# A change to a kernel

A Trainium2 kernel in raw Bass. Each change is traced through the code before it is run; then its result is given, and at the end why.

## The inputs

From the reference program:

~~~python
D_MODEL = 1024
BATCH = 1
SEQ = 1024
DEPTH = 2
GRID_W = 64
CTX_LEN = 256
N_EVEN = (DEPTH + 1) // 2
N_ODD = DEPTH // 2
EPS = 1e-6
CHUNK = 128
A_WIDTH = D_MODEL // 2
A_GROUPS = 4
A_GROUP_W = A_WIDTH // A_GROUPS
B_WIDTH = D_MODEL // 2
B_CH = 16
B_GROUPS = B_WIDTH // B_CH
B_STATE = 64
EVEN_IN = 3 * A_WIDTH + 2 * B_WIDTH
EVEN_MIX = A_WIDTH + B_WIDTH
HEAD_DIM = 128
N_Q = D_MODEL // HEAD_DIM
N_KV = 2
Q_PER_KV = N_Q // N_KV
C_WIDTH = N_Q * HEAD_DIM
KV_WIDTH = N_KV * HEAD_DIM
ODD_IN = 2 * C_WIDTH + 2 * KV_WIDTH
Q_BLOCK = 128
ROPE_THETA = 10000.0
ROPE_PAIRS = HEAD_DIM // 4
kernel_name = "hybrid_gmlp_s5_gqa_prefix_trunk"
~~~

The reference program's inputs, by name, type and shape:

~~~text
x: float32 [1, 1024, 1024]
c: float32 [1, 1024]
ctx: float32 [1, 256, 1024]
c_ctx: float32 [1024]
norm_g: float32 [2, 1024]
w_mod: float32 [2, 1024, 3072]
b_mod: float32 [2, 3072]
we_in: float32 [1, 1024, 2560]
we_out: float32 [1, 1024, 1024]
gm_v_g: float32 [1, 512]
gm_w_s: float32 [1, 4, 128, 128]
gm_b_s: float32 [1, 4, 128]
s5_lam_re: float32 [1, 2, 32, 64]
s5_lam_im: float32 [1, 2, 32, 64]
s5_log_dt: float32 [1, 2, 32]
s5_b_re: float32 [1, 2, 32, 64, 16]
s5_b_im: float32 [1, 2, 32, 64, 16]
s5_c_re: float32 [1, 2, 32, 16, 64]
s5_c_im: float32 [1, 2, 32, 16, 64]
s5_d: float32 [1, 512]
s5_w_glu: float32 [1, 512, 512]
s5_b_glu: float32 [1, 512]
wo_in: float32 [1, 1024, 2560]
wo_out: float32 [1, 1024, 1024]
q_norm_g: float32 [1, 128]
k_norm_g: float32 [1, 128]
final_g: float32 [1024]
~~~

## The kernel

This version passes the check below. Parts that the changes do not touch are left out, as marked.

~~~python
import math
from contextlib import ExitStack
import numpy as np
from concourse import mybir
F32 = mybir.dt.float32
F32R = mybir.dt.float32r
I32 = mybir.dt.int32
ACT = mybir.ActivationFunctionType
ALU = mybir.AluOpType
AX = mybir.AxisListType
P = 128
D = 1024
KT = D // P
NCTX, SEQ = 256, 1024
TOK = NCTX + SEQ
CT, LT = NCTX // P, SEQ // P
TT = CT + LT
EPS = 1e-6
# ... lines 19 to 21 left out
G = 32
HC = 16
NS = 64
NCH = TOK // CH
# ... lines 26 to 32 left out
QC = 256
# ... lines 34 to 40 stand in the diff
        def sb(name, n, dt=F32):
            return es.enter_context(nc.sbuf_tensor(name, [P, n], dt))
        def sem(name):
            return es.enter_context(nc.semaphore(name))
# ... lines 45 to 51 left out
        def region(name, n, *layouts):
            got = []
            for i, parts in enumerate(layouts):
                with ExitStack() as own:
                    at = 0
                    for part, offset, words in parts:
                        if offset > at:
                            own.enter_context(nc.sbuf_tensor(f"{name}_skip{i}_{at}", [P, offset - at], F32))
                        got.append(own.enter_context(nc.sbuf_tensor(part, [P, words], F32R))[:, :])
                        at = offset + words
            return [sb(name, n)] + got
        RA, a_hi, ot_hi_a, p_lo, p_hi = region("region_a", 10240, [("a_hi", 0, 10240)],
                                               [("ot_hi_a", 0, 5120), ("p_lo", 5120, 2560), ("p_hi", 7680, 2560)])
        RB, b_lo, ones_r, nm, KTh, KTl, Vl = region(
            "region_b", 10240, [("b_lo", 0, 10240)], [("ones_r", 1152, P), ("neg_max", 1280, 1024), ("k_t_hi", 5120, 2560), ("k_t_lo", 7680, 2560)],
            [("v_lo", 2560, 2560)])
        RC, c_lo, Vh, ot_hi_c = region("region_c", 10240, [("c_lo", 0, 10240)], [("v_hi", 0, 2560), ("ot_hi_c", 6144, 3072)])
        RD, OTl, qTh, qTl = region("region_d", (NCH + 1) * 2 * G, [("ot_lo", 0, 8192), ("q_t_hi", 8192, 1024), ("q_t_lo", 9216, 1024)])
# ... lines 70 to 74 left out
        small = sb("small", 336)
        L8 = sb("lam8", P)
        rt = sb("rec_tmp", P)
        mrow = sb("mod_row", P)
        ps = es.enter_context(nc.psum_tensor("ps", [P, 8, 512], F32))
# ... lines 80 to 94 left out
        modc = [sm(48).rearrange("p (b c) -> p b c", c=2) for _ in range(2)]
        hA = [sm(16).rearrange("p (k c) -> p k c", c=2) for _ in range(2)]
        ssq, msq, rstd = sm(10), sm(10), sm(10)
        smax = sm(8).rearrange("p (i h) -> p i h", i=2)
        rinv = sm(HPK)
        epsc, onec = sm(1), sm(1)
# ... lines 101 to 107 stand in the diff
        hT0 = RB[:, :].rearrange("p (k t) -> p k t", t=TOK)
# ... lines 109 to 140 left out
        OTh = [(ot_hi_a[:, D * t:D * t + D] if t < 5 else ot_hi_c[:, D * (t - 5):D * (t - 4)]).rearrange("p (h q) -> p h q", q=P)
# ... lines 142 to 147 stand in the diff
        xstg = [ring[:, 2 * SLOT + 1280 * i:2 * SLOT + 1280 * i + 1280].rearrange("p (s n) -> p s n", n=NCH) for i in (0, 1, 2, 0)]
        BB = RD[:, 1024:2048].rearrange("p (r g h) -> p r g h", r=2, h=HC)
        Cx = RD[:, 2048:3072].rearrange("p (r g h) -> p r g h", r=2, h=HC)
# ... lines 151 to 173 left out
        (dt, xe, kf, rr, ex, mg, s_, c_, r2, odd, sg, sn, cn, lr, li, fr, fi, t1, t2, t3, den, msk, t4, th) = s5t
        even, sin_sign, cos_sign = ex, msk, t4
        param_ops = []
        ki, kj = shc(G).bitcast(I32), shc(G).bitcast(I32)
# ... lines 178 to 186 left out
        fgb = shared[:, 1024:2048]
        qjunk = shared[:, 2304:2560]
        qss, qms, qrs = (shared[:, 2048 + 84 * i:2132 + 84 * i] for i in range(3))
        s_ld_const, s_ld_par, s_ld_b, s_ld_v, s_ld_ws, s_ld_bs = (
            sem("ld_const"), sem("ld_par"), sem("ld_b"), sem("ld_v"), sem("ld_ws"), sem("ld_bs"))
        s_ld_d, s_ld_gain, s_ld_fin, s_stored, s_w_hi, s_w_lo = (
            sem("ld_d"), sem("ld_gain"), sem("ld_fin"), sem("stored"), sem("w_hi"), sem("w_lo"))
        s_mod_ev, s_rt0, s_rs0, s_xna, s_mod_row = (
            sem("mod_ev"), sem("rt0"), sem("rs0"), sem("xna"), sem("mod_row"))
        s_x1 = [sem(f"x1_{i}") for i in range(4)]
        s_gate_out, s_gate_in = ([sem(f"{n}{i}") for i in range(2)] for n in ("gate_out", "gate_in"))
        s_mix_hi, s_sq1, s_rt1, s_xn1, s_h1_tr = (
            sem("mix_hi"), sem("sq1"), sem("rt1"), sem("xn1"), sem("h1_tr"))
        s_h1_hi, s_h1_t, s_h1_lo, s_a_oh, s_a_ol = (
            sem("h1_hi"), sem("h1_t"), sem("h1_lo"), sem("a_oh"), sem("a_ol"))
        s_chain, s_ld_cols, s_consts, s_par_ok, s_cond_ok = (
# ... lines 203 to 210 stand in the diff
            sem("cop_out"), sem("k_mm"), sem("k_ev"), sem("kt_out"), sem("mod_tr"))
        s_h_hi, s_xs_mm, s_xs_ev, s_h_lod, s_ws_tr, s_ws_ev = (
            sem("h_hi"), sem("xs_mm"), sem("xs_ev"), sem("h_lod"), sem("ws_tr"), sem("ws_ev"))
# ... lines 214 to 238 left out
        s_u_in, s_u_in3, s_gb_in, s_y_in, s_y_in3, s_k_dd, s_ga_half, s_pchain, s_trig = (
            sem("u_in"), sem("u_in3"), sem("gb_in"), sem("y_in"), sem("y_in3"), sem("k_dd"), sem("ga_half"), sem("pchain"), sem("trig"))
        ld_x = [sem(f"ld_x{i}") for i in range(5)]
        w_in = [sem(f"w_in{i}") for i in range(NSLOT)]
# ... lines 243 to 249 stand in the diff
        splits = front + [("out0", q) for q in range(4)] + [("kv", q) for q in range(2)]
# ... lines 251 to 255 left out
        before = {u: ([None] + [w for w in uses[:i] if place[w][0] == place[u][0]])[-1] for i, u in enumerate(uses)}
# ... lines 257 to 274 left out
        def slot_raw(u):
            return slot(u)[:, 0:SLOT // 2].rearrange("p (k n) -> p k n", n=QC)
# ... lines 277 to 288 stand in the diff
        def f_bank(j):
# ... lines 290 to 303 left out
        def _(sp):
# ... lines 305 to 332 left out
            def token_loads(dst, name):
                sp.dma_start(dst[:, 0:CT, :], ctx_in[0].rearrange("(t p) f -> p t f", p=P)).then_inc(name[0], 16)
                for t in range(0, LT, 2):
# ... lines 336 to 350 stand in the diff
            sp.wait_ge(s_par_ok, 1)
            sp.dma_start(wsraw, gm_w_s[0].rearrange("g p q -> p g q")).then_inc(s_ld_ws, 16)
# ... lines 353 to 422 left out
            for i in range(2 * LT):
                if i >= 2:
                    sp.wait_ge(s_a_gr, i - 1)
                sp.dma_start(gbuf[:, i % 2], gate_d[i // 2, i % 2].rearrange("p h q -> p (h q)")).then_inc(s_gate_in[i % 2], 16)
                if i == 0:
                    sp.wait_ge(s_q_ok, 4 * LT)
                    sp.wait_ge(s_gt_ev, 6)
                    sp.dma_start(fgb, final_g.rearrange("(o f) -> o f", o=1).broadcast_to([P, D])).then_inc(s_ld_fin, 16)
            sp.wait_ge(s_a_o, 2 * LT)
            for q in range(4):
                sp.wait_ge(s_x1[q], 16)
# ... lines 434 to 440 left out
        def _(pool):
            g = nc.gpsimd
            n = [0]
            def step(ins):
                n[0] += 1
                ins.then_inc(s_pchain, 1)
                pool.wait_ge(s_pchain, n[0])
            def tt(o, a, b, op):
                step(g.tensor_tensor(o, a, b, op))
            def ts(o, a, s1, op1, s2=None, op2=ALU.bypass):
# ... lines 451 to 456 stand in the diff
                tt(c_, c_, r2, ALU.mult)
# ... lines 458 to 502 left out
            def weights_rest(u):
                pool.wait_ge(s_w_hi, splits.index(u) + 1)
                wh, wl = slot_parts(u)
                g.tensor_tensor(wl, slot_raw(u), wh.bitcast(F32), ALU.subtract).then_inc(s_w_lo, 1)
# ... lines 507 to 548 left out
        def _(act):
            a = nc.scalar
            def copy(o, i):
                return a.activation(o, i, ACT.Copy)
            act.dma_start(ident[:], ident_in).then_inc(s_ld_const, 16)
# ... lines 554 to 561 stand in the diff
                    act.wait_ge(done, t)
                a.activation(junk, Xt, ACT.Square, accum_out=ssq[:, t:t + 1]).then_inc(done, 1)
            def weights_round(u):
                act.wait_ge(w_in[place[u][0]], 16 * (place[u][1] + 1))
                copy(slot_parts(u)[0], slot_raw(u)).then_inc(s_w_hi, 1)
            def mod_row(m):
                act.wait_ge(s_mod_mm, m + 1)
                if m:
                    act.wait_ge(s_mod_tr, m)
                copy(mrow[:], ps[:, 6, 0:P]).then_inc(s_mod_row, 1)
# ... lines 572 to 591 left out
            def between_tiles(work):
                for kind, i in work:
# ... lines 594 to 606 left out
                    if kind == "vg":
                        act.wait_ge(s_vn_ok, 1)
                        for t in range(i, i + 5):
# ... lines 610 to 657 stand in the diff
                between_tiles(after_v.get(t, ()))
# ... lines 659 to 750 left out
            for j in range(12):
                act.wait_ge(s_glu_mm, j + 1)
                nt = NCH * SCH[j % 3][1]
                a.activation(ps[:, j % 4, 0:nt], ps[:, j % 4, 0:nt], ACT.Sigmoid,
                             bias=bglu[:, j // 3:j // 3 + 1]).then_inc(s_glu_sg, 1)
# ... lines 756 to 758 left out
# ... lines 759 to 765 stand in the diff
                    a.activation(xn[t], x1[:, t], ACT.Copy, scale=rstd[:, t:t + 1]).then_inc(s_xna, 1)
            for q, (t0, nt) in enumerate(CHUNKS):
                for t in range(t0 // P, (t0 + nt) // P):
# ... lines 769 to 773 left out
                    squares(x1[:, t], xjunk, t, s_sq1)
                act.wait_ge(s_sq1, (t0 + nt) // P)
                cols = slice(t0 // P, (t0 + nt) // P)
                a.activation(rstd[:, cols], ssq[:, cols], ACT.Sqrt, bias=epsc, scale=1.0 / D).then_inc(s_rt1, 1)
                if q:
                    x1_norms(q, (4 * q - 1, 4 * q + 1))
            h1_evac(2)
            def head_squares(bank, c0, nh, seen):
# ... lines 782 to 864 left out
        def _(dve):
            v = nc.vector
            n = [0]
            def step(ins):
                n[0] += 1
                ins.then_inc(s_chain, 1)
                dve.wait_ge(s_chain, n[0])
            def tt(o, a, b, op):
                step(v.tensor_tensor(o, a, b, op))
            def ts(o, a, s1, op1, s2=None, op2=ALU.bypass):
                step(v.tensor_scalar(o, a, s1, s2, op1, op2))
            def cp(o, a):
                step(v.tensor_copy(o, a))
# ... lines 878 to 883 left out
            def row_rstd(c):
                ts(msq[:, c], ssq[:, c], 1.0 / D, ALU.mult, EPS, ALU.add)
                refined(ssq[:, c], msq[:, c], rstd[:, c])
# ... lines 887 to 890 left out
            def weights_rest(u):
                dve.wait_ge(s_w_hi, splits.index(u) + 1)
                wh, wl = slot_parts(u)
                v.tensor_tensor(wl, slot_raw(u), wh.bitcast(F32), ALU.subtract).then_inc(s_w_lo, 1)
            def exp_(o, xin):
# ... lines 896 to 908 left out
                cp(ki, kf)
# ... lines 910 to 940 stand in the diff
                                ps[:, 7, 256 * e:256 * e + 256].rearrange("p (a b c) -> p a b c", a=2, c=32)[:, :, :, 0:2],
                                bmod[0][:, 0:16].rearrange("p (a e b) -> p e a b", a=2, e=2)[:, e].unsqueeze(3).broadcast_to([P, 2, 4, 2]),
                                ALU.add).then_inc(s_mod_ev, 1)
                dve.wait_ge(s_mod_ev, e + 1)
                ks = slice(4 * e, 4 * e + 4)
                ts(hA[0][:, ks], modc[0][:, 8 + 4 * e:12 + 4 * e], 1.0, ALU.add)
                v.tensor_tensor(hA[0][:, ks], hA[0][:, ks], ng[0][:, ks].unsqueeze(2).broadcast_to([P, 4, 2]), ALU.mult).then_inc(s_mod_ok, 1)
                dve.wait_ge(s_mod_ok, e + 1)
            def h_rest(e, q):
# ... lines 950 to 961 stand in the diff
# ... lines 962 to 968 left out
# ... lines 969 to 987 stand in the diff
                                bmod[l][:, b0:b1].unsqueeze(2).broadcast_to([P, b1 - b0, 2]), ALU.add).then_inc(s_mod_ev, 1)
                dve.wait_ge(s_mod_ev, {6: 3, 10: 4, 12: 5}[k])
            def make_a(l):
                ts(hA[l], modc[l][:, 8:16], 1.0, ALU.add)
                v.tensor_tensor(hA[l], hA[l], ng[l].unsqueeze(2).broadcast_to([P, KT, 2]), ALU.mult).then_inc(s_mod_ok, 1)
                dve.wait_ge(s_mod_ok, l + 2)
            dve.wait_ge(s_pchain, param_ops[0])
            dve.wait_ge(s_ld_b, 16 * 2)
            F = [q.unsqueeze(2).broadcast_to([P, G, HC]) for q in (fr, fi)]
            tmp = ctmp.rearrange("p (g h) -> p g h", h=HC)
            tt(BB[:, 0], braw[:, 0], F[0], ALU.mult)
            tt(tmp, braw[:, 1], F[1], ALU.mult)
# ... lines 1000 to 1005 left out
            def build_cl(half):
# ... lines 1007 to 1009 left out
                for q in range(4):
# ... lines 1011 to 1020 left out
                    tt(CL[:, 1, g4], CL[:, 1, g4], cltmp, ALU.subtract)
                v.tensor_copy(cltmp[:, 0, 0, :], cltmp[:, 0, 1, :]).then_inc(s_cl_ok, 1)
                dve.wait_ge(s_cl_ok, half + 1)
            def k_diagonal(half):
                dve.wait_ge(s_ld_d, 16)
                dve.wait_ge(s_k_ev, 2 * half + 2)
                g16 = slice(16 * half, 16 * half + 16)
                tt(ddtmp[0:HC], ident[0:HC, 0:HC].unsqueeze(1).broadcast_to([HC, 16, HC]), dT[0:HC, g16].unsqueeze(2).broadcast_to([HC, 16, HC]), ALU.mult)
                v.tensor_tensor(Kt[0:HC, :, 0], Kt[0:HC, :, 0], ddtmp[0:HC], ALU.add).then_inc(s_k_dd, 1)
            def build_bl(q):
# ... lines 1031 to 1041 left out
                v.tensor_tensor(bl[:, 1], bl[:, 1], btmp, ALU.add).then_inc(s_bl_ok, 1)
# ... lines 1043 to 1051 stand in the diff
                step(v.bn_aggr(mv[:, t], bnst))
            ts(msq.unsqueeze(2), mv[:, :, 1:2], EPS, ALU.add)
# ... lines 1054 to 1059 stand in the diff
            dve.wait_ge(s_rt_ok, 1)
            refined(ssq, msq, rstd)
            v.scalar_tensor_tensor(out=msq, in0=mv[:, :, 0], scalar=-1.0, in1=rstd, op0=ALU.mult, op1=ALU.mult).then_inc(s_vn_ok, 1)
# ... lines 1063 to 1224 left out
            for j, (q, t) in enumerate(out_order):
                dve.wait_ge(s_o_mm, j + 1)
                if j >= 2:
                    dve.wait_ge(s_o_ok, j - 1)
                v.tensor_tensor(otmp[:, j % 2], ps[:, 4 + j % 4, 0:QC],
                                gtb[:, 1 if t < CT else 0, QC * q:QC * q + QC], ALU.mult).then_inc(s_o_t, 1)
                if q == 3 and t == 2:
                    dve.wait_ge(s_rt1, 1)
                    row_rstd(slice(0, 2))
                    x1_norm(0)
                    x1_norm(1)
                if q == 3 and t == 3:
                    for k in range(KT):
                        h1_full(0, k)
                if q == 3 and t == 5:
                    h1_rest(0)
                if q == 3 and t == 6:
                    dve.wait_ge(s_rt1, 2)
                    x1_rstd(slice(2, 6))
                    x1_norm(2)
                    x1_norm(4)
                if q == 3 and t == 7:
                    for k in range(KT):
                        h1_full(1, k)
            h1_rest(1)
            dve.wait_ge(s_rt1, 3)
            x1_rstd(slice(6, 10))
            x1_norm(6)
            x1_norm(8)
            for k in range(KT):
# ... lines 1255 to 1369 left out
            sums_inverse(2 * LT - 1)
            z_evac(2)
            gate_over_sums(2 * LT - 1)
            output(2 * LT - 1)
            dve.wait_ge(s_ld_fin, 16)
            for j in range(3, 4 * LT + 2):
                if j < 4 * LT:
                    z_evac(j)
                if j > 2 * LT + 2 and j % 2:
# ... lines 1379 to 1384 left out
        def _(pe):
            te = nc.tensor
# ... lines 1387 to 1390 left out
            def tr(o, i):
                m = i.shape[0]
                return te.transpose(o, i, ident[0:m, 0:m])
            pe.wait_ge(s_ld_const, 16)
            def mods(m):
                if m in off_ring:
                    pe.wait_ge(*{2: (s_ld_v, 16), 3: (s_ld_ws, 16)}[m])
                    w = off_ring[m].rearrange("p (k n) -> p k n", n=512)
                else:
                    w = slot_kn(arrived(*M[m]))
                if m:
                    pe.wait_ge(s_mod_row, m)
                for k in range(KT):
                    for f in range(4):
                        last = te.matmul(ps[32 * f:32 * f + 2, 6, 0:P], cond[:, k], w[:, k, P * f:P * f + P],
                                         start=k == 0, stop=k == KT - 1)
# ... lines 1407 to 1412 stand in the diff
                tr(ps[:, 7, P * i:P * i + P], mrow[:]).then_inc(s_mod_tr, 1)
            pe.wait_ge(s_consts, 3)
            pe.wait_ge(s_cond_ok, 1)
            def to_features(q, Xr, x_ok, tr_done, readers):
                t0, nt = CHUNKS[q]
                for k in range(KT):
                    j = KT * q + k
                    if j >= 4:
                        readers(j - 4)
                    for t in range(nt // P):
                        if k == 0:
# ... lines 1424 to 1452 stand in the diff
            def lags(half):
# ... lines 1454 to 1483 left out
            def between_tiles(work):
                for kind, i in work:
                    if kind == "mods":
# ... lines 1487 to 1492 stand in the diff
# ... lines 1493 to 1495 left out
                    if kind == "lags":
                        lags(i)
                    if kind == "bop":
                        for j in range(i, i + 4):
                            bop_transposes(j)
            def token_part(weights, bank, c0, tokens, ks=range(KT), last_k=KT - 1):
                wh, wl = weights
                o = ps[:, bank, c0:c0 + QC]
                for k in ks:
                    th, tl = tokens(k)
                    te.matmul(o, th, wh[:, k], start=k == 0, stop=False)
                    te.matmul(o, th, wl[:, k], start=False, stop=False)
                    last = te.matmul(o, tl, wh[:, k], start=False, stop=k == last_k)
                return last
            def feature_part(weights, bank, fs, tokens, nt, ks):
                wh, wl = weights
                o = ps[:, bank, 0:nt]
                for k in ks:
                    th, tl = tokens(k)
                    te.matmul(o, wh[:, k, fs], th, start=k == 0, stop=False)
                    te.matmul(o, wh[:, k, fs], tl, start=False, stop=False)
                    last = te.matmul(o, wl[:, k, fs], th, start=False, stop=k == KT - 1)
# ... lines 1518 to 1546 stand in the diff
                t0, nt = CHUNKS[q]
# ... lines 1548 to 1842 left out
def kernel(**inputs):
# ... lines 1844 to 1847 left out
    def declare(name, a):
        arrays[name] = a
        args.append(nc.dram_tensor(name, a.shape, mybir.dt.from_np(a.dtype), kind="ExternalInput").ap())
# ... lines 1851 to 1853 left out
    laid = {name: inputs[name] for name in names}
    order = np.arange(W).reshape(FB, 8, HC).transpose(0, 2, 1).reshape(W)
    laid["we_in"], laid["we_out"] = inputs["we_in"].copy(), inputs["we_out"].copy()
    for part in (3, 4):
        laid["we_in"][:, :, part * W:part * W + W] = inputs["we_in"][:, :, part * W + order]
# ... lines 1859 to 1871 stand in the diff
# ... lines 1872 to 1879 left out
~~~

## The check

Each version is built for the chip and then run in the instruction-level simulator with its race detector on. The run must end, and the outputs must be finite and agree with the reference within bounds. A version can fail by a data race, a semaphore race, a deadlock, NaN or inf, wrong values, a read of memory that it has not written, or a refusal by the build. The simulator fills memory that was never written with NaN and refuses most reads of bytes that still belong to an earlier tile. The race detector takes semaphore waits and drains, with what follows from them, as order. Queue order serves between TensorE's matmuls and transposes, except in the row-tile case below; on another engine it does not order a compute instruction's write after an earlier compute instruction's read, whatever the distance. It also counts as data races, when nothing orders them, two engines on one PSUM bank and 32-partition quadrant, reads included; two matmuls from different row tiles of one tiling mode into one bank and quadrant; and two Pool instructions in which different Q7 cores both read or both write the same 16 partitions, the cores being counted from each operand's start partition. A wait on an engine's compute instruction covers its earlier compute instructions. Most reads of SBUF or PSUM bytes last written under another tensor's name are refused, padding included.

## Change 1, to the kernel above

~~~diff
--- before.py
+++ after.py
@@ -34,7 +34,7 @@
 CHUNKS = [(0, 256), (256, 512), (768, 512)]
 LN2_HI, LN2_LO = 0.693359375, -2.12194440e-4
 PIO2 = (1.5703125, 4.83751296997e-4, 7.54978995489e-8)
-def build(nc, x, ctx_in, cols_in, w_mod, we_in, we_out, gm_w_s, gm_b_s,
+def build(nc, x, ctx_in, xt_in, cols_in, w_mod, we_in, we_out, gm_w_s, gm_b_s,
           lam_in, s5_log_dt, b_in, c_in, s5_d, s5_w_glu, wo_in, wo_out, q_norm_g, k_norm_g, final_g,
           ident_in, cos_in, sin_in, out):
     with ExitStack() as es:
@@ -101,7 +101,7 @@
         bnst = sm(6)
         mv = sm(20).rearrange("p (t a) -> p t a", a=2)
         dT = sm(G)
-        X = RA[:, :].rearrange("p (t f) -> p t f", f=D)
+        XQ = RA[:, :].rearrange("p (k t) -> p k t", t=TOK)
         hi, h_lo = (q.rearrange("p (k t) -> p k t", t=TOK) for q in (a_hi, b_lo))
         NP, LAG = 5, 4
         p_lo, p_hi = (q.rearrange("p (s q) -> p s q", q=512) for q in (p_lo, p_hi))
@@ -142,6 +142,7 @@
                for t in range(LT)]
         fjunk = RC[:, 0:1024]
         zt = RB[:, 8192:10240].rearrange("p (a n) -> p a n", a=8)
+        rstd_rows = RD[:, 5120:5120 + TOK]
         braw = RD[:, 0:1024].rearrange("p (r g h) -> p r g h", r=2, h=HC)
         bstage = RD[:, 0:1024].rearrange("p (a m) -> p a m", a=2)
         cltmp = RD[:, 9728:10240].rearrange("p (g k o) -> p g k o", g=4, o=HC)
@@ -203,8 +204,8 @@
             sem("chain"), sem("ld_cols"), sem("consts"), sem("par_ok"), sem("cond_ok"))
         s_mod_mm, s_mod_ok, s_sq, s_rt_req, s_rt_ok = (
             sem("mod_mm"), sem("mod_ok"), sem("sq"), sem("rt_req"), sem("rt_ok"))
-        s_h_tr, s_h_eva, s_h_evd, s_v_mm, s_v_ev = (
-            sem("h_tr"), sem("h_eva"), sem("h_evd"), sem("v_mm"), sem("v_ev"))
+        s_bc_mm, s_bc_ok, s_z, s_v_mm, s_v_ev, s_ss_mm, s_z2 = (
+            sem("bc_mm"), sem("bc_ok"), sem("z"), sem("v_mm"), sem("v_ev"), sem("ss_mm"), sem("z2"))
         s_vn_ok, s_vg_ok, s_bl_ok, s_bl_tr, s_bl_ev, s_cl_ok = (
             sem("vn_ok"), sem("vg_ok"), sem("bl_ok"), sem("bl_tr"), sem("bl_ev"), sem("cl_ok"))
         s_cop_out, s_k_mm, s_k_ev, s_kt_out, s_mod_tr = (
@@ -243,7 +244,7 @@
         M = [("mod0", b) for b in (0, 2, 1, 3, 4, 5)] + [("mod1", b) for b in range(6)]
         off_ring = {2: RC[:, 0:SLOT], 3: RC[:, 5120:5120 + SLOT]}
         front = [(kind, q) for kind in ("v", "xs", "gb", "u", "ga") for q in range(2)]
-        early = [(M[0], 0), (M[1], 1), (("v", 0), 2), (("v", 1), 0), (M[4], 1), (M[5], 1), (("xs", 0), 1), (("xs", 1), 0),
+        early = [(M[0], 0), (("v", 0), 2), (M[1], 1), (("v", 1), 0), (M[4], 1), (M[5], 1), (("xs", 0), 1), (("xs", 1), 0),
                  (("gb", 0), 1), (("bop", 0), 0), (("bop", 1), 2), (("gb", 1), 0), (M[6], 2), (("u", 0), 2), (("u", 1), 1),
                  (M[7], 0), (M[8], 0), (M[9], 0), (("ga", 0), 2), (M[10], 0), (M[11], 0), (("ga", 1), 1), (("ct", 0), 0),
                  (("ct", 1), 2), (("ct", 2), 1), (("ct", 3), 0), (("out0", 0), 2), (("glu", 0), 1)]
@@ -277,12 +278,16 @@
         def slot_parts(u):
             i = place[u][0]
             return [q.rearrange("p (k n) -> p k n", n=QC) for q in (w_split[2 * i + 1], w_split[2 * i])]
+        BCB = (2, 3, 7)
+        def sums(q):
+            t0, nt = CHUNKS[q]
+            return ps[:, 6, P:P + nt // P] if q == 2 else ps[:, 1, t0 // P:(t0 + nt) // P]
         VB = (4, 5, 0, 1, 2, 3, 4, 5, 4, 5)
         CB = (6, 7, 4, 5)
-        after_v = {1: [("mods", 4)], 2: [("cols", 4)], 5: [("mods", 5)], 6: [("cols", 5), ("xs", 0)], 7: [("bop", 0)], 8: [("bop", 4)],
-                   9: [("lags", 0)]}
-        after_xs = {0: [("xs", 1)], 2: [("bop", 8)], 4: [("ws", 0)], 5: [("lags", 1)], 6: [("gb", 0), ("bop", 12)], 7: [("vg", 0)],
-                    8: [("vg", 5)]}
+        after_v = {1: [("bc", 2)], 2: [("mods", 4)], 3: [("cols", 4)], 5: [("mods", 5)], 6: [("cols", 5)], 7: [("xs", 0), ("bop", 0)],
+                   9: [("bop", 4)]}
+        after_xs = {1: [("xs", 1)], 2: [("lags", 0)], 4: [("bop", 8)], 5: [("ws", 0)], 7: [("lags", 1)], 8: [("gb", 0), ("bop", 12)],
+                    9: [("vg", 0)], 10: [("vg", 5)]}
         after_f = {2: [("mods", 6)], 3: [("cols", 6)], 5: [("u", 0)], 8: [("u", 1)], 13: [("mods", 7)], 14: [("cols", 7)],
                    15: [("mods", 8)], 16: [("cols", 8)], 17: [("mods", 9)], 18: [("cols", 9), ("ga", 0)], 21: [("mods", 10)],
                    22: [("cols", 10)], 23: [("mods", 11), ("ga", 1)], 24: [("cols", 11)]}
@@ -336,15 +341,27 @@
                     sp.dma_start(dst[:, CT + t:CT + t + 2, :],
                                  x[0, t * P:(t + 2) * P, :].rearrange("(t p) f -> p t f", p=P)).then_inc(name[1 + t // 2], 16)
             sp.dma_start(colv, cols_in).then_inc(s_ld_cols, 16)
-            token_loads(X, ld_x)
-            ring_load(*M[0])
-            ring_load(*M[1])
-            ring_load("v", 0)
-            for m, done in ((2, s_ld_v), (3, s_ld_ws)):
+            xt = xt_in.rearrange("p (k t) -> p k t", t=TOK)
+            def feature_load(ks, q, done):
+                t0, nt = CHUNKS[q]
+                sp.dma_start(hT0[:, ks, t0:t0 + nt], xt[:, ks, t0:t0 + nt]).then_inc(done, 16)
+            def off_ring_load(m, done):
                 b = M[m][1]
                 sp.dma_start(off_ring[m].rearrange("p (k n) -> p k n", n=512),
                              w_mod[0][:, 512 * b:512 * b + 512].rearrange("(k p) n -> p k n", p=P)).then_inc(done, 16)
+            feature_load(slice(0, KT), 0, ld_x[0])
+            feature_load(slice(0, 4), 1, ld_x[1])
+            feature_load(slice(4, KT), 1, ld_x[2])
+            ring_load(*M[0])
+            ring_load("v", 0)
+            ring_load(*M[1])
             ring_load("v", 1)
+            off_ring_load(2, s_ld_v)
+            feature_load(slice(0, 4), 2, ld_x[3])
+            feature_load(slice(4, KT), 2, ld_x[4])
+            off_ring_load(3, s_ld_ws)
+            sp.dma_start(braw.rearrange("p r g h -> p (r g h)"), b_in).then_inc(s_ld_b, 16)
+            sp.dma_start(Cx.rearrange("p r g h -> p (r g h)"), c_in).then_inc(s_ld_b, 16)
             ring_load(*M[4])
             ring_load(*M[5])
             ring_load("xs", 0)
@@ -451,6 +468,20 @@
                 step(g.tensor_scalar(o, a, s1, s2, op1, op2))
             def cp(o, a):
                 step(g.tensor_copy(o, a))
+            def scale_tokens(ks, q, n):
+                t0, nt = CHUNKS[q]
+                pool.wait_ge(s_bc_ok, q + 1)
+                z = hT0[:, ks, t0:t0 + nt]
+                g.tensor_tensor(z, z, rstd_rows[:, t0:t0 + nt].unsqueeze(1).broadcast_to([P, n, nt]), ALU.mult).then_inc(s_z, 1)
+            scale_tokens(slice(0, KT), 0, KT)
+            scale_tokens(slice(0, 4), 1, 4)
+            scale_tokens(slice(4, KT), 1, 4)
+            t0, nt = CHUNKS[2]
+            pool.wait_ge(s_sq, 5)
+            for i, m in enumerate((4, 2, 1)):
+                a, b = XQ[:, 0:m, t0:t0 + nt], XQ[:, m:2 * m, t0:t0 + nt]
+                g.tensor_tensor(a, a, b, ALU.add).then_inc(s_z, 1)
+                pool.wait_ge(s_z, 4 + i)
             pool.wait_ge(s_trig, 1)
             ts(c_, r2, -1.0 / 3628800, ALU.mult, 1.0 / 40320, ALU.add)
             for q in (-1.0 / 720, 1.0 / 24, -0.5, 1.0):
@@ -554,8 +585,6 @@
             act.dma_start(lam2, lam_in).then_inc(s_ld_par, 16)
             for d in range(2):
                 act.dma_start(ldt[d * NS:(d + 1) * NS], s5_log_dt[0, d:d + 1].broadcast_to([NS, G])).then_inc(s_ld_par, 16)
-            act.dma_start(braw.rearrange("p r g h -> p (r g h)"), b_in).then_inc(s_ld_b, 16)
-            act.dma_start(Cx.rearrange("p r g h -> p (r g h)"), c_in).then_inc(s_ld_b, 16)
             act.dma_start(dT[0:HC], s5_d).then_inc(s_ld_d, 16)
             def squares(Xt, junk, t, done):
                 if t:
@@ -610,48 +639,57 @@
                             a.activation(vt[:, t], vt[:, t], ACT.Identity, bias=msq[:, t:t + 1], scale=rstd[:, t:t + 1]).then_inc(s_vg_ok, 1)
             act.wait_ge(s_ld_cols, 16)
             a.activation(cond, cond, ACT.Silu).then_inc(s_cond_ok, 1)
-            for t in range(TT):
-                act.wait_ge(ld_x[t // 2], 16)
-                squares(X[:, t], RB[:, 0:D], t, s_sq)
-            act.wait_ge(s_sq, TT)
-            act.wait_ge(s_consts, 2)
-            a.activation(rstd, ssq, ACT.Sqrt, bias=epsc, scale=1.0 / D).then_inc(s_rt0, 1)
-            act.wait_ge(s_rs0, 1)
-            for t in range(0, TT, 2):
-                a.activation(X[:, t], X[:, t], ACT.Copy, scale=rstd[:, t:t + 1]).then_inc(s_xna, 1)
-                if t == 4:
-                    mod_row(0)
-            def raw_evac(q, ks):
+            def feature_squares(i, ks, q):
                 t0, nt = CHUNKS[q]
-                for k in ks:
-                    j = KT * q + k
-                    act.wait_ge(s_h_tr, j + 1)
-                    copy(hT0[:, k, t0:t0 + nt], ps[:, j % 4, 0:nt]).then_inc(s_h_eva, 1)
+                act.wait_ge(ld_x[i], 16)
+                a.activation(XQ[:, ks, t0:t0 + nt], hT0[:, ks, t0:t0 + nt], ACT.Square).then_inc(s_sq, 1)
+            def token_cols(q):
+                t0, nt = CHUNKS[q]
+                return slice(t0 // P, (t0 + nt) // P)
+            def token_root(q):
+                act.wait_ge(s_ss_mm, q + 1)
+                act.wait_ge(s_consts, 2)
+                a.activation(rstd[:, token_cols(q)], sums(q), ACT.Sqrt, bias=epsc, scale=1.0 / D).then_inc(s_rt0, 1)
+            def rstd_copy(q):
+                t0, nt = CHUNKS[q]
+                act.wait_ge(s_bc_mm, q + 1)
+                copy(rstd_rows[:, t0:t0 + nt], ps[:, BCB[q], 0:nt]).then_inc(s_bc_ok, 1)
             def h_round(e, q):
                 t0, nt = CHUNKS[q]
                 ci = 1 if q == 0 else 0
-                act.wait_ge(s_h_eva, 5 * q + 5)
-                act.wait_ge(s_h_evd, 3 * q + 3)
+                act.wait_ge(s_z, 1 if q == 0 else 2 + e)
                 act.wait_ge(s_mod_ok, e + 1)
                 for k in range(4 * e, 4 * e + 4):
                     a.activation(hi[:, k, t0:t0 + nt], hT0[:, k, t0:t0 + nt], ACT.Identity,
                                  bias=modc[0][:, k, ci:ci + 1], scale=hA[0][:, k, ci:ci + 1]).then_inc(s_h_hi, 1)
-            raw_evac(0, (0, 2, 3, 5, 6))
+            def h_round2():
+                t0, nt = CHUNKS[2]
+                for k in range(KT):
+                    act.wait_ge(s_z2, k + 1)
+                    a.activation(hi[:, k, t0:t0 + nt], hT0[:, k, t0:t0 + nt], ACT.Identity,
+                                 bias=modc[0][:, k, 0:1]).then_inc(s_h_hi, 1)
+            feature_squares(0, slice(0, KT), 0)
+            feature_squares(1, slice(0, 4), 1)
+            token_root(0)
+            feature_squares(2, slice(4, KT), 1)
+            token_root(1)
+            rstd_copy(0)
+            weights_round(("v", 0))
+            mod_row(0)
+            rstd_copy(1)
             mod_row(1)
-            raw_evac(1, (0, 2, 3, 5, 6))
-            weights_round(("v", 0))
-            act.wait_ge(s_h_tr, 16)
             h_round(0, 0)
+            h_round(0, 1)
+            weights_round(("v", 1))
             mod_row(2)
-            h_round(0, 1)
-            raw_evac(2, (0, 2, 3, 5, 6))
-            act.wait_ge(s_h_tr, 24)
+            feature_squares(3, slice(0, 4), 2)
+            feature_squares(4, slice(4, KT), 2)
             mod_row(3)
-            h_round(0, 2)
             h_round(1, 0)
             h_round(1, 1)
-            weights_round(("v", 1))
-            h_round(1, 2)
+            token_root(2)
+            rstd_copy(2)
+            h_round2()
             for t in range(TT):
                 act.wait_ge(s_v_mm, t + 1)
                 copy(vt[:, t], ps[:, VB[t], :]).then_inc(s_v_ev, 1)
@@ -759,7 +797,7 @@
             for u in splits[splits.index(("out0", 2)):splits.index(("kv", 0)) + 1]:
                 weights_round(u)
             def x1_norms(q, tiles):
-                act.wait_ge(s_rs0, q + 1)
+                act.wait_ge(s_rs0, q + 3)
                 for t in tiles:
                     if t == 3:
                         act.wait_ge(s_x1[0], 16)
@@ -910,31 +948,33 @@
                 ts(kj, ki, 23, ALU.logical_shift_left)
                 tt(ex, ex, kj.bitcast(F32), ALU.mult)
                 tt(o, ex, msk, ALU.mult)
+            def token_rstd(q):
+                t0, nt = CHUNKS[q]
+                c = slice(t0 // P, (t0 + nt) // P)
+                dve.wait_ge(s_rt0, q + 1)
+                ts(msq[:, c], sums(q), 1.0 / D, ALU.mult, EPS, ALU.add)
+                step(v.reciprocal(rstd[:, c], rstd[:, c]))
+                tt(ssq[:, c], rstd[:, c], rstd[:, c], ALU.mult)
+                tt(ssq[:, c], ssq[:, c], msq[:, c], ALU.mult)
+                ts(ssq[:, c], ssq[:, c], -0.5, ALU.mult, 1.5, ALU.add)
+                v.tensor_tensor(rstd[:, c], rstd[:, c], ssq[:, c], ALU.mult).then_inc(s_rs0, 1)
             exp_(dt, ldt)
+            token_rstd(0)
+            token_rstd(1)
             tt(xe, lamr, dt, ALU.mult)
-            exp_(mg, xe)
             tt(th, lami, dt, ALU.mult)
-            ts(ki, th, 2.0 / math.pi, ALU.mult)
-            cp(kf, ki)
-            cp(rr, th)
+            ts(kj, th, 2.0 / math.pi, ALU.mult)
+            cp(odd, kj)
+            cp(sg, th)
             for q in PIO2:
-                ts(t1, kf, -q, ALU.mult)
-                tt(rr, rr, t1, ALU.add)
-            tt(r2, rr, rr, ALU.mult)
+                ts(t1, odd, -q, ALU.mult)
+                tt(sg, sg, t1, ALU.add)
+            tt(r2, sg, sg, ALU.mult)
             ts(s_, r2, 1.0 / 362880, ALU.mult, -1.0 / 5040, ALU.add)
             for q in (1.0 / 120, -1.0 / 6, 1.0):
                 tt(s_, s_, r2, ALU.mult)
                 ts(s_, s_, q, ALU.add)
-            tt(s_, s_, rr, ALU.mult)
-            dve.wait_ge(s_rt0, 1)
-            row_rstd(slice(0, TT))
-            v.tensor_copy(small[:, 335:336], small[:, 0:1]).then_inc(s_rs0, 1)
-            def raw_evac(q, ks):
-                t0, nt = CHUNKS[q]
-                for k in ks:
-                    j = KT * q + k
-                    dve.wait_ge(s_h_tr, j + 1)
-                    v.tensor_copy(hT0[:, k, t0:t0 + nt], ps[:, j % 4, 0:nt]).then_inc(s_h_evd, 1)
+            tt(s_, s_, sg, ALU.mult)
             def half_evac(e):
                 dve.wait_ge(s_mod_tr, 2 * e + 2)
                 v.tensor_tensor(modc[0][:, 0:16].rearrange("p (a e b) c -> p e a b c", a=2, e=2)[:, e],
@@ -950,12 +990,30 @@
                 t0, nt = CHUNKS[q]
                 ci = 1 if q == 0 else 0
                 for k in range(4 * e, 4 * e + 4):
-                    dve.wait_ge(s_h_hi, 12 * e + 4 * q + k % 4 + 1)
+                    dve.wait_ge(s_h_hi, 8 * e + 4 * q + k % 4 + 1)
                     z = hT0[:, k, t0:t0 + nt]
                     ts(z, z, hA[0][:, k, ci:ci + 1], ALU.mult, modc[0][:, k, ci:ci + 1], ALU.add)
                     v.tensor_tensor(h_lo[:, k, t0:t0 + nt], z, hi[:, k, t0:t0 + nt].bitcast(F32), ALU.subtract).then_inc(s_h_lod, 1)
-            for t in range(1, TT, 2):
-                v.tensor_scalar(X[:, t], X[:, t], rstd[:, t:t + 1], None, ALU.mult).then_inc(s_xn1, 1)
+            def h_last(ks):
+                t0, nt = CHUNKS[2]
+                if ks[0] == 0:
+                    dve.wait_ge(s_bc_ok, 3)
+                for k in ks:
+                    z = hT0[:, k, t0:t0 + nt]
+                    v.scalar_tensor_tensor(out=z, in0=z, scalar=hA[0][:, k, 0:1], in1=rstd_rows[:, t0:t0 + nt],
+                                           op0=ALU.mult, op1=ALU.mult).then_inc(s_z2, 1)
+                for k in ks:
+                    dve.wait_ge(s_h_hi, 16 + k + 1)
+                    v.scalar_tensor_tensor(out=h_lo[:, k, t0:t0 + nt], in0=hT0[:, k, t0:t0 + nt], scalar=modc[0][:, k, 0:1],
+                                           in1=hi[:, k, t0:t0 + nt].bitcast(F32), op0=ALU.add, op1=ALU.subtract).then_inc(s_h_lod, 1)
+            weights_rest(("v", 0))
+            half_evac(0)
+            h_rest(0, 0)
+            h_rest(0, 1)
+            weights_rest(("v", 1))
+            exp_(mg, xe)
+            cp(kf, odd)
+            ts(ki, odd, 1.0, ALU.mult)
             ts(kj, ki, 1, ALU.bitwise_and)
             cp(odd, kj)
             ts(even, odd, -1.0, ALU.mult, 1.0, ALU.add)
@@ -969,19 +1027,12 @@
             tt(th, lami, lami, ALU.mult)
             tt(den, den, th, ALU.add)
             v.reciprocal(den, den).then_inc(s_trig, 1)
-            raw_evac(0, (1, 4, 7))
-            half_evac(0)
-            raw_evac(1, (1, 4, 7))
-            weights_rest(("v", 0))
-            h_rest(0, 0)
-            h_rest(0, 1)
-            raw_evac(2, (1, 4, 7))
             half_evac(1)
-            h_rest(0, 2)
             h_rest(1, 0)
             h_rest(1, 1)
-            weights_rest(("v", 1))
-            h_rest(1, 2)
+            token_rstd(2)
+            h_last(range(4))
+            h_last(range(4, KT))
             def mod_evac(l, k, b0, b1):
                 dve.wait_ge(s_mod_tr, k)
                 v.tensor_tensor(modc[l][:, b0:b1], ps[:, 7, 0:32 * (b1 - b0)].rearrange("p (b c) -> p b c", c=32)[:, :, 0:2],
@@ -1043,9 +1094,8 @@
                 dve.wait_ge(s_bl_ok, q + 1)
             build_bl(0)
             build_bl(1)
-            mod_evac(0, 6, 16, 24)
+            weights_rest(("xs", 0))
             build_cl(0)
-            weights_rest(("xs", 0))
             for t in range(TT):
                 dve.wait_ge(s_v_ev, t + 1)
                 step(v.bn_stats(bnst, vt[:, t]))
@@ -1054,6 +1104,7 @@
             v.tensor_copy(ssq, msq).then_inc(s_rt_req, 1)
             build_bl(2)
             weights_rest(("xs", 1))
+            mod_evac(0, 6, 16, 24)
             k_diagonal(0)
             build_cl(1)
             build_bl(3)
@@ -1407,6 +1458,8 @@
                 last.then_inc(s_mod_mm, 1)
             def mod_cols(m):
                 pe.wait_ge(s_mod_row, m + 1)
+                if m == 4:
+                    pe.wait_ge(s_bc_ok, 3)
                 if m in (2, 4, 6, 10):
                     pe.wait_ge(s_mod_ev, {2: 1, 4: 2, 6: 3, 10: 4}[m])
                 i = m % 6 % 4
@@ -1424,29 +1477,37 @@
                             pe.wait_ge(*x_ok(t0 // P + t))
                         last = tr(ps[:, j % 4, t * P:t * P + P], Xr[t0 // P + t][:, P * k:P * k + P])
                     last.then_inc(tr_done, 1)
-            def h0_readers(j):
-                q, k = divmod(j, KT)
-                if k in (1, 4, 7):
-                    pe.wait_ge(s_h_evd, 3 * q + (1, 4, 7).index(k) + 1)
-                else:
-                    pe.wait_ge(s_h_eva, 5 * q + (0, 2, 3, 5, 6).index(k) + 1)
-            def x0_ok(t):
-                return s_xn1 if t % 2 else s_xna, t // 2 + 1
             def x1_ok(t):
                 if t >= 3 and t % 2:
-                    return s_xna, TT // 2 + (t - 1) // 2
-                return s_xn1, TT // 2 + (t + 1 if t < 3 else t // 2 + 2)
+                    return s_xna, (t - 1) // 2
+                return s_xn1, (t + 1 if t < 3 else t // 2 + 2)
             def h1_readers(j):
                 pe.wait_ge(s_h1_t, j + 1)
-            x0 = ([X[:, t] for t in range(TT)], x0_ok, s_h_tr, h0_readers)
+            def token_sums(q, e):
+                t0, nt = CHUNKS[q]
+                for i in range(nt // P):
+                    for k in (range(KT) if e is None else range(4 * e, 4 * e + 4)):
+                        last = te.matmul(sums(q)[:, i:i + 1], XQ[:, k, t0 + P * i:t0 + P * i + P], onec, start=k == 0, stop=k == KT - 1)
+                return last
+            def rstd_across(q):
+                t0, nt = CHUNKS[q]
+                pe.wait_ge(s_rs0, q + 1)
+                for i in range(nt // P):
+                    t = t0 // P + i
+                    last = tr(ps[:, BCB[q], P * i:P * i + P], rstd[:, t:t + 1].broadcast_to([P, P]))
+                last.then_inc(s_bc_mm, 1)
+            pe.wait_ge(s_sq, 1)
+            token_sums(0, None).then_inc(s_ss_mm, 1)
+            pe.wait_ge(s_sq, 2)
+            token_sums(1, 0)
+            pe.wait_ge(s_sq, 3)
+            token_sums(1, 1).then_inc(s_ss_mm, 1)
+            rstd_across(0)
             mods(0)
+            rstd_across(1)
             mod_cols(0)
-            to_features(0, *x0)
             mods(1)
             mod_cols(1)
-            to_features(1, *x0)
-            mods(2)
-            mod_cols(2)
             def split_of(u):
                 pe.wait_ge(s_w_lo, splits.index(u) + 1)
                 return slot_parts(u)
@@ -1487,6 +1548,9 @@
                         mods(i)
                     if kind == "cols":
                         mod_cols(i)
+                    if kind == "bc":
+                        pe.wait_ge(s_mod_ev, 2)
+                        rstd_across(i)
                     if kind == "ws":
                         pe.wait_ge(s_mod_row, 6)
                         pe.wait_ge(s_ld_ws, 32)
@@ -1518,29 +1582,35 @@
                 return last
             def v_part(w, t, q, ks=range(KT)):
                 return token_part(w, VB[t], QC * q, lambda k: [z[:, k, t * P:t * P + P] for z in (hi, h_lo)], ks)
-            ws = split_of(("v", 0))
+            ws = [split_of(("v", 0))]
             for t in range(6):
                 if t == 2:
-                    to_features(2, *x0)
+                    mods(2)
+                    mod_cols(2)
+                for k in range(4):
+                    if t in (0, 2):
+                        pe.wait_ge(s_h_lod, k + 1 if t == 0 else k + 5)
+                    v_part(ws[0], t, 0, (k,))
+            ws.append(split_of(("v", 1)))
+            for t in range(6):
+                if t == 2:
                     mods(3)
+                if t == 3:
                     mod_cols(3)
-                if t in (0, 2):
-                    pe.wait_ge(s_h_lod, {0: 4, 2: 8}[t])
-                if t >= 2:
-                    h0_readers(18 + t)
-                v_part(ws, t, 0, range(4))
-            for t in range(6):
-                if t in (0, 2):
-                    pe.wait_ge(s_h_lod, {0: 16, 2: 20}[t])
-                v_part(ws, t, 0, range(4, KT))
-            ws = [ws, split_of(("v", 1))]
+                v_part(ws[1], t, 1, range(4))
+            t0, nt = CHUNKS[2]
+            pe.wait_ge(s_z, 6)
+            for i in range(nt // P):
+                last = te.matmul(sums(2)[:, i:i + 1], XQ[:, 0, t0 + P * i:t0 + P * i + P], onec, start=True, stop=True)
+            last.then_inc(s_ss_mm, 1)
             for t in range(TT):
-                if t == 6:
-                    pe.wait_ge(s_h_lod, 24)
+                if t in (0, 2, 6):
+                    pe.wait_ge(s_h_lod, {0: 12, 2: 16, 6: 24}[t])
                 if t >= 6:
                     pe.wait_ge(s_v_ev, t - 5 if t < 8 else t - 1)
-                    v_part(ws[0], t, 0)
-                v_part(ws[1], t, 1).then_inc(s_v_mm, 1)
+                ks = range(4 if t < 6 else 0, KT)
+                v_part(ws[0], t, 0, ks)
+                v_part(ws[1], t, 1, ks).then_inc(s_v_mm, 1)
                 between_tiles(after_v.get(t, ()))
             def f_part(j, kind, bank, ks=range(KT)):
                 fb, q = divmod(j, 3)
@@ -1859,13 +1929,14 @@
     laid["we_out"][:, W:2 * W] = inputs["we_out"][:, W + order]
     laid["s5_w_glu"] = inputs["s5_w_glu"][:, order][:, :, order]
     laid["s5_b_glu"] = inputs["s5_b_glu"][:, order]
+    laid["xt"] = np.concatenate([inputs["ctx"][0], inputs["x"][0]]).T.reshape(KT, P, TOK).transpose(1, 0, 2).reshape(P, KT * TOK)
     rows = [laid[name].reshape(-1, P) for name in ("c", "c_ctx", "b_mod", "norm_g", "s5_b_glu", "gm_v_g")]
     laid["cols"] = np.concatenate(rows).T
     laid["lam"] = np.stack([inputs[name][0].transpose(0, 2, 1).reshape(P, G) for name in ("s5_lam_re", "s5_lam_im")], 1).reshape(P, 2 * G)
     laid["s5_b"] = np.stack([inputs[name][0].transpose(0, 2, 1, 3).reshape(P, G * HC) for name in ("s5_b_re", "s5_b_im")], 1).reshape(P, -1)
     laid["s5_c"] = np.stack([inputs[name][0].transpose(0, 3, 1, 2).reshape(P, G * HC) for name in ("s5_c_re", "s5_c_im")], 1).reshape(P, -1)
     laid["s5_d"] = inputs["s5_d"].reshape(G, HC).T
-    for name in ("x", "ctx", "cols", "w_mod", "we_in", "we_out", "gm_w_s", "gm_b_s", "lam", "s5_log_dt", "s5_b", "s5_c",
+    for name in ("x", "ctx", "xt", "cols", "w_mod", "we_in", "we_out", "gm_w_s", "gm_b_s", "lam", "s5_log_dt", "s5_b", "s5_c",
                  "s5_d", "s5_w_glu", "wo_in", "wo_out", "q_norm_g", "k_norm_g", "final_g"):
         declare(f"in_{name}", np.ascontiguousarray(laid[name]))
     freqs = 10000.0 ** (-np.arange(HD // 4, dtype=np.float32) / np.float32(HD // 4))
~~~

### Trace

1. Hunks in order.
- `build` gains `xt_in`. `X` over RA becomes `XQ` (feature-major). `rstd_rows = RD[:, 5120:6400]` is new.
- Semaphores `h_tr`, `h_eva`, `h_evd` go; `bc_mm`, `bc_ok`, `z`, `ss_mm`, `z2` come.
- `early` swaps M[1] and ("v", 0). `BCB = (2, 3, 7)`. `sums(q)` is bank 1 columns 0:2 and 2:6, or bank 6 columns 128:132. `after_v` and `after_xs` are redrawn.
- SP loads features into `hT0` (RB) through `ld_x[0..4]`, and takes the `b_in` and `c_in` loads.
- Pool scales `hT0` in place for chunks 0 and 1, then adds eight squares of chunk 2 into one.
- ACT squares, takes roots, copies rstd rows and rounds `hi`. `x1_norms` waits on `s_rs0` q + 3.
- DVE adds `token_rstd` and `h_last`, and splits its trig work.
- PE adds `token_sums` and `rstd_across`; the V matmuls are reordered and `mod_cols(4)` waits for `s_bc_ok` 3.
- The host adds `laid["xt"]`.

2. Host layout. The concatenation is [1280, 1024]; its transpose reshaped to (8, 128, 1280) and then transposed to (128, 8, 1280) gives p, k, t, with feature 128k+p. SP slices `xt[:, ks, t0:t0+nt]` likewise. Context tokens come first, as CHUNKS[0] expects. Layout closes.

3. Pool counts on `s_z`. Three scale instructions give 1, 2, 3. The adds give 4, 5, 6, each followed by a wait for 4, 5, 6. `h_round` waits for 1 at q=0, for 2 at (e=0, q=1) and for 3 at (e=1, q=1), matching the slices 0:8, 0:4, 4:8. PE waits for 6 before reading `XQ[:, 0]` of chunk 2. The adds read squares after `s_sq` 5, the last of five `feature_squares`. Counts close.

4. Does `hi` overwrite squares that are still needed? Both lie in RA. `h_round(0, 0)` follows `token_root(0)` and `token_root(1)` on ACT, which waited for `s_ss_mm` 1 and 2, so PE has finished reading chunks 0 and 1. Chunk 2 of `hi` is written after `token_root(2)` and `s_ss_mm` 3, which follows Pool's last add through `s_z` 6. `feature_squares(3)` and `(4)` write columns 768:1280 only, disjoint from rounded chunks 0 and 1. This reuse closes.

5. `s_h_hi` and `s_h_lod`. ACT rounds (0,0), (0,1), (1,0), (1,1): counts 4, 8, 12, 16, then eight more to 24. DVE waits for 8e+4q+k%4+1: first 1, middle (e=1, q=0, k=4) 9, last (1,1,7) 16; `h_last` waits for 17 to 24. PE waits for 1..4 at t=0, 5..8 at t=2, then 12, 16 and 24. These agree with DVE's issue order.

6. Bank 1 at the start. PE code:
`token_sums(0, None).then_inc(s_ss_mm, 1)`, `pe.wait_ge(s_sq, 2)`, `token_sums(1, 0)`, `pe.wait_ge(s_sq, 3)`, `token_sums(1, 1)`.
ACT code: `feature_squares(0, ...)` gives `s_sq` 1, `feature_squares(1, ...)` gives 2, then `token_root(0)`, then `feature_squares(2, ...)` gives 3.
For q=0, `sums` is `ps[:, 1, 0:2]`; for q=1 it is `ps[:, 1, 2:6]`. Columns differ, but the bank is the same and every access covers all 128 partitions. Can ACT read bank 1 while PE writes it?
`token_root(0)` waits for `s_ss_mm` 1, which orders only the q=0 matmuls before the read. `s_sq` 2 is raised by an ACT instruction issued before the Sqrt, so it does not put the Sqrt before `token_sums(1, 0)`. In the other direction, nothing makes the Sqrt wait for those sixteen matmuls, since `s_ss_mm` 2 comes only after `token_sums(1, 1)`. The Sqrt read and the matmul writes are therefore unordered. The Trainium skill's PSUM page says two engines on one bank and quadrant collide even at disjoint columns.

7. DVE on the same bank. `token_rstd(0)` waits for `s_rt0` 1 and reads `sums(0)` in its first `ts`. PE's `token_sums(1, 1)` waits only for `s_sq` 3, an ACT increment. No PE wait on `s_rs0` stands before it; `pe.wait_ge(s_rs0, q + 1)` is first met in `rstd_across(0)`, afterwards. This second pair, DVE read against PE write of bank 1, is unordered too.

8. Accumulation flags in `token_sums(1, 0)`. For i=0, k=0 starts and k=1..3 add in column 2. Then i=1, k=0 has `start` set. By the skill's PSUM page this clears the written bits of the whole bank on the quadrants touched, column 2 included; i=2 and i=3 do so again. `token_sums(1, 1)` for i=0, k=4 has start false and finds a clear bit, so it overwrites. Columns i=0, 1, 2 keep only features 512..1023; i=3 keeps all eight. The mean square of tokens 256..639 is about half of what it should be, so rstd is about 1.4 times too large. The q=0 call finishes each column before the next start and is sound.

9. The V groups meet the same rule. `v_part(ws[0], t, 0, (k,))` for k 0..3 leaves columns 0:256 of VB[t] open. `v_part(ws[1], t, 1, range(4))` then starts columns 256:512 of the same bank and clears the bits. The later `v_part(ws[0], t, 0, ks)` with ks 4..7 overwrites the first half for t=0..5. Before the change the q=0 group was complete before the q=1 group started.

10. Other banks, briefly. Bank 6 columns 128:132: DVE's read of `sums(2)` precedes `s_rs0` 3, on which `rstd_across(2)` waits at t=1, before `mods(4)` at t=2. Bank 7 for BCB[2] waits for `s_mod_ev` 2, and `mod_cols(4)` waits for `s_bc_ok` 3. Banks 2 and 3: V tiles 4 and 5 follow `s_h_lod` 8, which lies behind both `rstd_copy` calls through `s_bc_ok`, `s_z` and `s_h_hi`. No conflict there.

11. Weighing. On a chip, steps 8 and 9 give wrong finite values. Steps 6 and 7 are pairs without an ordering edge on any schedule, met among the first PE instructions, and the check counts two engines on one bank and quadrant as a data race. The forecast is a race on PSUM bank 1 between the root's read and the second chunk's sums, with wrong values behind it.

Verdict before the run: it fails with a data race (chance of passing: 3 in 100).

### Result

The version failed with a data race.

~~~text
PsumBankConflict: PSUM bank conflict (core 0): Activation READ(ps) and the earlier PE WRITE(ps) both use PSUM bank 1, partitions 0-31, and nothing orders them: the earlier instruction is PE instruction #21 and engine Activation is only synchronized with PE instructions through #16.
Prior Instruction I-6456 :  PE Matmult out=[dt.float32@ps_set+515:[[4096, 128], [1, 1]]] in=[dt.float32@small_set+259:[[336, 128], [1, 1]], dt.float32@region_a_set+384:[[10240, 128], [1, 128]]] start_tensor_calc=True stop_tensor_calc=False tile_size=(128, 128) tile_position=(0, 0) 
Current Instruction I-1226 : ACT Activation wait:S[consts]>=2 out=[dt.float32@small_set+236:[[336, 128], [1, 2]]] in=[dt.float32@ps_set+512:[[4096, 128], [1, 2]], dt.float32@small_set+258:[[336, 128], [1, 1]], 0.0009765625, 0] func=ActivationFunctionType.Sqrt  update:S[rt0]++1
~~~

## Trying a fix

Step 6 found it: the Activation READ is `token_root(0)`'s Sqrt, covered through PE #16, and PE #21 is `token_sums(1, 0)`, i=1, k=0, writing `ps_set+515` in bank 1. Step 7's DVE pair shares that cause. Steps 8 and 9 name interleaved accumulations, mended too.

~~~diff
--- before.py
+++ after.py
@@ -282,5 +282,5 @@
         def sums(q):
             t0, nt = CHUNKS[q]
-            return ps[:, 6, P:P + nt // P] if q == 2 else ps[:, 1, t0 // P:(t0 + nt) // P]
+            return ps[:, 6, P:P + nt // P] if q == 2 else ps[:, 1 - q, t0 // P:(t0 + nt) // P]
         VB = (4, 5, 0, 1, 2, 3, 4, 5, 4, 5)
         CB = (6, 7, 4, 5)
@@ -1499,8 +1499,6 @@
             pe.wait_ge(s_sq, 1)
             token_sums(0, None).then_inc(s_ss_mm, 1)
-            pe.wait_ge(s_sq, 2)
-            token_sums(1, 0)
             pe.wait_ge(s_sq, 3)
-            token_sums(1, 1).then_inc(s_ss_mm, 1)
+            token_sums(1, None).then_inc(s_ss_mm, 1)
             rstd_across(0)
             mods(0)
@@ -1593,10 +1591,6 @@
                     v_part(ws[0], t, 0, (k,))
             ws.append(split_of(("v", 1)))
-            for t in range(6):
-                if t == 2:
-                    mods(3)
-                if t == 3:
-                    mod_cols(3)
-                v_part(ws[1], t, 1, range(4))
+            mods(3)
+            mod_cols(3)
             t0, nt = CHUNKS[2]
             pe.wait_ge(s_z, 6)
@@ -1609,7 +1603,6 @@
                 if t >= 6:
                     pe.wait_ge(s_v_ev, t - 5 if t < 8 else t - 1)
-                ks = range(4 if t < 6 else 0, KT)
-                v_part(ws[0], t, 0, ks)
-                v_part(ws[1], t, 1, ks).then_inc(s_v_mm, 1)
+                v_part(ws[0], t, 0, range(4 if t < 6 else 0, KT))
+                v_part(ws[1], t, 1).then_inc(s_v_mm, 1)
                 between_tiles(after_v.get(t, ()))
             def f_part(j, kind, bank, ks=range(KT)):
~~~

Sums of chunk 0 stay in bank 1 and those of chunk 1 go to bank 0, so neither the Sqrt nor the DVE read meets them. V tile 2 reuses bank 0 only after `s_h_lod` 5, behind both reads. Each column and each V half now finishes before the next start in its bank, with all counts unchanged. The main risk is a second fault in left-out lines: the redrawn `after_v` and `after_xs`, the later `mod_evac`, or `rstd_rows` in RD. Chance of passing: 66 in 100.

The patched version passed the check.

The run confirms that the patched version passes the check; it was not run on a chip. The patch cures the race by parting the banks. It gives up two overlaps: the sums of chunk 1 wait for `s_sq` 3 before they start, and the early pass over `ws[1]` is folded into the final loop. The bank split and the two reorderings were run together, so none is proven alone.

## Why change 1 failed

The deciding rule is in the message and the Trainium skill's PSUM page: two engines may not use one bank and quadrant unordered, even at disjoint columns. Before the change the row squares were summed by ACT's `accum_out` into `ssq`, so no PSUM bank was involved.

A run on a chip could go wrong too. That page reports wrong data for colliding readers and an error status when the accesses coincide; whether they coincide in this kernel is not run.

The trace in hindsight. Step 6 decided it: same bank, all partitions, and only the q=0 matmuls ordered before the read. The failing run settles the ACT pair only; step 7's DVE pair was never reported by itself. The trace missed a third pair on bank 1: `token_root(1)`'s Sqrt on ACT waits only for `s_ss_mm` 2 and `s_consts` 2, so nothing orders its read against DVE's read of `sums(0)` in `token_rstd(0)`, and two reads count as well. The bank split parts that pair too. Steps 8 and 9 were not run alone either, but follow from the page's bit-clearing rule. The patched version has neither: each column of sums, and each half of a V tile, ends before the next `start` in its bank.

To carry over. When new small results of successive chunks share a PSUM bank and quadrant, check that each other engine's read of one chunk is ordered against the matmuls of the next, and against any third engine's read of the next. Where groups in one bank and quadrant are interleaved, count the matmuls with `start` set too.
